# A change to a kernel

A Trainium2 kernel in raw Bass. Each change is traced through the code before it is run; then its result is given, and at the end why.

## The inputs

From the reference program:

~~~python
D_MODEL = 2048
BATCH = 1
SEQ = 512
DEPTH = 1
PLE_DIM = 256
D_CONV = D_MODEL // 2
CONV_K = 3
D_REC = D_MODEL // 2
HG_HEAD_DIM = 128
HG_HEADS = D_REC // HG_HEAD_DIM
HG_VDIM = D_REC // HG_HEADS
CHUNK = 64
EPS = 1e-6
LB_FLOOR = 1e-30
IN_SPLITS = [D_CONV, D_CONV, D_CONV, D_CONV,
             D_REC, D_REC, D_REC, D_REC,
             D_MODEL, D_MODEL]
IN_COLS = sum(IN_SPLITS)
ATTN_WIDTH = D_MODEL // 2
HEAD_DIM_ATTN = 128
N_HEADS_ATTN = ATTN_WIDTH // HEAD_DIM_ATTN
DILATION_PATTERNS = ((128, 1), (512, 4), (2048, 16))
RET_WIDTH = D_MODEL // 2
N_HEADS_RET = 4
RET_V_DIM = RET_WIDTH // N_HEADS_RET
RET_QK_DIM = RET_V_DIM // 2
RET_CHUNK = 128
MIX_WIDTH = ATTN_WIDTH + RET_WIDTH
IN_SPLIT_SIZES = (ATTN_WIDTH, ATTN_WIDTH, ATTN_WIDTH, ATTN_WIDTH,
                  N_HEADS_RET * RET_QK_DIM, N_HEADS_RET * RET_QK_DIM, RET_WIDTH, RET_WIDTH)
IN_PROJ_WIDTH = sum(IN_SPLIT_SIZES)
NORM_EPS = 1e-6
MASK_VALUE = -1e30
_drawn_inputs = setup_inputs
def setup_inputs(seed=0):
    out = dict(first_inputs(seed))
    for name, value in second_inputs(seed + 1).items():
        if name != "x":
            out[name + "_2"] = value
    return out
def setup_inputs(seed=0):
    import zlib
    import numpy as np
    out = dict(_drawn_inputs(seed))
    spreads = {}
    factors = {'norm_mix_g': 3.964,
     'hg_norm_g': 8.0,
     'ple_norm_g': 8.0,
     'final_norm_g': 2.703,
     'norm_gain_2': 8.0,
     'b_ada_2': 3.572,
     'final_gain_2': 2.844}
    for name, (base, spread) in spreads.items():
        noise = np.random.default_rng([zlib.crc32(name.encode()), seed]).standard_normal(out[name].shape)
        drawn = base * np.exp(spread * noise) if base else spread * noise
        out[name] = __import__('jax').numpy.asarray(drawn.astype(out[name].dtype))
    for name, factor in factors.items():
        out[name] = (out[name] * factor).astype(out[name].dtype)
    return out
~~~

## The kernel

This version passes the check below. Parts that the changes do not touch are left out, as marked.

~~~python
from collections import deque
import numpy as np
import concourse.bass as bass
from concourse import mybir
F32 = mybir.dt.float32
F32R = mybir.dt.float32r
F16 = mybir.dt.float16
U16 = mybir.dt.uint16
ALU = mybir.AluOpType
ACT = mybir.ActivationFunctionType
S = 512
D = 2048
# ... lines 13 to 29 left out
class Signal:
    def __init__(self, nc, name, by=1):
        self.sem, self.by, self.n, self.at = nc.alloc_semaphore(name), by, 0, {}
    def step(self, *events):
        self.n += self.by
        for e in events:
            assert e not in self.at, e
            self.at[e] = self.n
        return self.by
# ... lines 39 to 41 left out
    def wait_ge(self, signal, value):
        if self.met.get(signal, 0) < value:
            self.e.wait_ge(signal.sem, value)
            self.met[signal] = value
# ... lines 46 to 49 left out
def write_out(programs):
    asked = {name: None for name in programs}
    moved = True
    while programs and moved:
        moved = False
        for name in list(programs):
            while True:
                q = asked[name]
                if q is not None and q[1] not in q[0].at:
                    break
                moved = True
                try:
                    asked[name] = programs[name].send(None if q is None else q[0].at[q[1]])
# ... lines 63 to 79 left out
def idle(n):
    for _ in range(n):
        yield
class Turns:
    def __init__(self):
        self.chores, self.specials, self.pace, self.owed = deque(), deque(), 1.0, 0.0
# ... lines 86 to 90 left out
    def after_step(self):
        yield from self.piece(self.chores)
        self.owed += self.pace
# ... lines 94 to 102 left out
class Feed:
    def __init__(self, part):
        self.part, self.n = part, 0
    def upto(self, n):
        while self.n < n:
            self.n += 1
            yield from to_pause(self.part)
GROUPS = []
def _plan():
    cg, bg, xa, za, q, fl, iv, og = [1024 * i for i in range(8)]
    ga, gb = 8192, 10240
# ... lines 114 to 120 left out
    for name, w, nk, c in (("ga", "w_in", 16, ga), ("gb", "w_in", 16, gb), ("wa", "w_a", 8, 0), ("wb", "w_b", 8, 0)):
# ... lines 122 to 139 left out
FIRST = {}
UNITS = []
for _name, _w, _r, _nk, _c in GROUPS:
    FIRST[_name] = len(UNITS)
    for _k in range(0, _nk, 2):
        _row = _r + (_k + 8) % 16 * 128 if _name[0] == "out" else _r + _k * (64 if _name[0] in ("ga", "gb") else 128)
# ... lines 146 to 148 left out
KEPT = range(FIRST["out", 3], FIRST["out", 3] + NKEPT)
LASTU = range(FIRST["out", 3], len(UNITS))
KORDER = list(range(8, 16)) + list(range(8))
SEVEN = range(FIRST["ga", 0], FIRST["wa", 0])
# ... lines 153 to 159 stand in the diff
        return k + 1
    return min(n + AHEAD if n or k else 0, len(UNITS) - 1) + 1
def lo_upto(n, k):
    return hi_upto(n, k) if n < 2 else min(hi_upto(n, k), n + AHEAD + k % 2)
# ... lines 164 to 167 left out
def build(nc, xT, pT, vec, logits, cst, masks, ident, w_in, w_a, w_b, w_o, w_gate, w_proj,
# ... lines 169 to 171 left out
    T, A, V, G, Y = (Engine(e) for e in (nc.tensor, nc.scalar, nc.vector, nc.gpsimd, nc.sync))
    base = 16512
    def sb(name, shape, dt, at):
        return nc.alloc_sbuf_tensor_at(name, [128] + shape, dt, offset=base + at)
# ... lines 176 to 186 left out
    VV = sb("V", [NVEC], F32, C0 + 3072)
# ... lines 188 to 190 left out
    W0 = C0 + 3680 + 4 * NVEC
    KEPT_H = sb("KEPT_H", [NKEPT, 2, 512], F32R, W0 + 32768)
    KEPT_L = sb("KEPT_L", [NKEPT, 2, 512], F32R, W0 + 53248)
    GB = sb("GB", [2, 512], F32, W0 + 90112)
    GN = sb("GN", [512], F32, W0 + 94208)
    def high_of(m):
# ... lines 197 to 204 stand in the diff
    TXH = sb("TXH", [3, 8, 256], F32R, W0)
    TXL = sb("TXL", [3, 8, 256], F32R, W0 + 49152)
    OUT7 = [sb(f"OUT7_{u}", [4, 512], F32, W0 + 32768 + 8192 * u) for u in range(2)]
    def sums_of(m):
        n = m - SEVEN[0]
# ... lines 210 to 212 left out
    def split_free(m):
        if m in SEVEN:
            n = m - SEVEN[0]
            if n < 2:
                return [(xlo, ("t2", 7))]
            return [(dense, ("unit", m - 3 if n > 2 else SEVEN[0] - 1))]
        if m - SEVEN[-1] in (1, 2, 3):
            return [(dense, ("unit", SEVEN[-2])), (lo, SEVEN[-1])]
        if m in KEPT:
            return [(xlo, ("y", KORDER[-1])), (side, ("ao", 7))]
        if m in LASTU:
            return [(dense, ("unit", KEPT[0] - 1))]
        return [(dense, ("unit", m - NSPL))] * (m >= NSPL)
# ... lines 226 to 232 left out
    bank = [nc.alloc_psum_tensor(f"bank{i}", [128, 512], F32) for i in range(8)]
    dense = Signal(nc, "dense_matmuls")
# ... lines 235 to 238 left out
    xlo = Signal(nc, "operand_lo")
# ... lines 240 to 245 left out
    ld = {name: Signal(nc, f"load_{name}", 16) for name in
          ("vec", "log", "idn", "msk", "x0", "x1", "x2", "x4", "x7", "x11", "w0", "ya0", "ya1", "ya2", "ya3", "o", "sga0",
           "sga1", "sga2", "sga3", "sgb", "xt0", "xt1", "xt2", "xt3", "p", "cst",
           "ada0", "ada1", "ada2", "ada3", "ada4", "ada5", "ada6", "c0", "c1", "x3_0", "x3_1", "x3_2", "x3_3", "gate", "gain")}
# ... lines 250 to 264 left out
    def take(n, low, high):
        got = [b for b in age if shared[0] or low <= b < high][:n]
# ... lines 267 to 278 left out
    def pe_dense(name, xh, xl, ready, swap=False, kmap=None, fed=False, cols=slice(0, 512)):
        nk = NK[name]
        mine = take(4, 0, NDENSE)
        banks[name] = mine
        gone = [held[b] for b in mine]
        for i, b in enumerate(mine):
            held[b] = (free_by(name), (name, i))
        for k in range(nk):
            n = FIRST[name] + k // 2
            wh, wl = high_of(n), low_of(n)
            if fed and k == 0:
                work = [(0, i, (j,)) for j in range(3) for i in range(4)]
            elif fed and k == 1:
                work = [(1, i, (0, 1, 2)) for i in range(4)]
            else:
                work = [(k - k % 2 + j, i + k % 2 * 2, (0, 1, 2)) for i in range(2) for j in range(2)]
            for q, i, parts in work:
                kk = kmap[q] if kmap else q
                b = mine[i]
                c = slice(i * 128, i * 128 + 128)
                if swap:
                    pairs = [(xh[:, kk, c], wh[:, q % 2]), (xl[:, kk, c], wh[:, q % 2]),
                             (xh[:, kk, c], wl[:, q % 2])]
                else:
                    pairs = [(wh[:, q % 2, c], xh[:, kk]), (wh[:, q % 2, c], xl[:, kk]),
                             (wl[:, q % 2, c], xh[:, kk])]
                for j in parts:
                    l, r = pairs[j]
                    if j == 0:
                        T.wait_ge(hi, (yield hi, n if n or q else "first"))
                        T.wait_ge(xhi, (yield xhi, (ready, kk)))
                        if q == 0 and gone[i]:
                            T.wait_ge(gone[i][0], (yield gone[i]))
                    if j == 1:
                        T.wait_ge(xlo, (yield xlo, (ready, kk)))
                    if j == 2:
                        T.wait_ge(lo, (yield lo, n if n or q else "first"))
                    first, final = q == 0 and j == 0, q == nk - 1 and j == 2
                    ins = nc.tensor.matmul(bank[b][:, cols], l, r[:, cols], start=first, stop=final)
                    done = [(name, i)] * (j == 2 and q == nk - 1)
                    done += [("unit", n)] * (j == 2 and k % 2 == 1 and (q, i) == work[-1][:2])
                    if done:
                        ins.then_inc(dense.sem, dense.step(*done))
            if name[0] == "z" and k == 15:
                pe_turns.rest(2)
            yield from pe_turns.after_step()
    made = {"hi": 0, "lo": 0, "load": 0}
    def act_dense(name, feed=None, ahead=2):
        for k in range(NK[name]):
            n = FIRST[name] + k // 2
            while made["hi"] < hi_upto(n, k):
# ... lines 330 to 341 left out
                if m in SEVEN:
                    u = (m - SEVEN[0]) % 3
                    nc.scalar.copy(WH7[u][:, 0:3], raw_blocks(m)[:, 0:3]).then_inc(hi.sem, hi.step(("plain", m)))
                    A.wait_ge(dve, (yield dve, ("s4", m)))
                    nc.scalar.copy(WH7[u][:, 3:7], sums_of(m)[:, :, :]).then_inc(hi.sem, hi.step(m))
# ... lines 347 to 411 left out
    def load_unit():
# ... lines 413 to 415 left out
        if m >= NRAW:
            Y.wait_ge(lo, (yield lo, m - NRAW))
            if 0 <= m - NRAW - FIRST["qr", 0] < 8:
                Y.wait_ge(dve, (yield dve, ("bq", 2 * (m - NRAW - FIRST["qr", 0]) + 1)))
# ... lines 420 to 445 left out
    def seven_pe(name):
        mine = take(7, 0, 8)
        banks[name] = mine
        gone = [held[b] for b in mine]
        for i, b in enumerate(mine):
            held[b] = (ev_d if i else ev_a, (name, i))
        for u in range(8):
# ... lines 453 to 455 left out
            T.wait_ge(xlo, (yield xlo, ("t2", u)))
            for i, which in enumerate(PRODUCTS):
                right_high, right_low = token_block(which, u)
                made_by = ("plain", n) if SLOT[which] < 3 else n
                T.wait_ge(hi, (yield hi, made_by))
                T.wait_ge(lo, (yield lo, made_by))
                if u == 0 and gone[i]:
                    T.wait_ge(gone[i][0], (yield gone[i]))
# ... lines 464 to 479 left out
    def seven_out_dve(name):
        out = OUT7[gate_index(name) % 2]
        product = {which: bank[banks[name][i]][:, :].rearrange("p (j t) -> p j t", j=2) for i, which in enumerate(PRODUCTS)}
        at = {which: (name, i) for i, which in enumerate(PRODUCTS)}
        V.wait_ge(ev_a, (yield ev_a, at["11"]))
        V.wait_ge(dense, (yield dense, at["s2"]))
        nc.vector.tensor_tensor(quarter(out, 1, 0), product["s2"], quarter(out, 0, 0), ALU.subtract
                                ).then_inc(ev_d.sem, ev_d.step(at["s2"]))
        nc.vector.tensor_tensor(quarter(out, 0, 0), quarter(out, 0, 0), product["12"], ALU.add
                                ).then_inc(ev_d.sem, ev_d.step(at["12"]))
        V.wait_ge(dense, (yield dense, at["s1"]))
        V.wait_ge(ev_d, (yield ev_d, at["s2"]))
        nc.vector.tensor_tensor(quarter(out, 0, 1), quarter(out, 1, 0), product["s1"], ALU.add
                                ).then_inc(ev_d.sem, ev_d.step((name, "u4")))
        nc.vector.tensor_tensor(quarter(out, 1, 0), quarter(out, 1, 0), product["s3"], ALU.subtract
                                ).then_inc(ev_d.sem, ev_d.step(at["s3"]))
        V.wait_ge(ev_d, (yield ev_d, at["s3"]))
        nc.vector.tensor_tensor(quarter(out, 1, 1), quarter(out, 1, 0), product["s1"], ALU.add
                                ).then_inc(ev_d.sem, ev_d.step(at["s1"]))
        V.wait_ge(dense, (yield dense, at["s4"]))
        nc.vector.tensor_tensor(quarter(out, 0, 1), product["s4"], quarter(out, 0, 1), ALU.subtract
                                ).then_inc(ev_d.sem, ev_d.step(at["s4"]))
        V.wait_ge(dense, (yield dense, at["22"]))
        nc.vector.tensor_tensor(quarter(out, 1, 0), quarter(out, 1, 0), product["22"], ALU.subtract
                                ).then_inc(ev_d.sem, ev_d.step(at["22"]))
# ... lines 505 to 525 left out
    def token_sums_dve():
# ... lines 527 to 530 left out
        def split(k):
# ... lines 532 to 534 left out
            nc.vector.tensor_tensor(TXL[:, :, k], HF[k % 2][:, 3:6], TXH[:, :, k].bitcast(F32), ALU.subtract
                                    ).then_inc(xlo.sem, xlo.step(("t", k)))
        def split_second(k):
            V.wait_ge(xhi, (yield xhi, ("t2", k)))
            nc.vector.tensor_tensor(XL[:, k, SECOND_HALF], T2[:, k], XH[:, k, SECOND_HALF].bitcast(F32),
                                    ALU.subtract).then_inc(xlo.sem, xlo.step(("t2", k)))
        for u in range(8):
            t = HF[u % 2]
            if u > 1:
                V.wait_ge(xlo, (yield xlo, ("t", u - 2)))
# ... lines 545 to 567 left out
    def token_sums_act():
        yield from idle(7)
        A.wait_ge(dve, (yield dve, ("o", 7)))
        def split_second(k):
            A.wait_ge(dense, (yield dense, ("unit", FIRST["og", 1] + k // 2)))
# ... lines 573 to 586 left out
    def weight_sums_dve(m):
        blocks, sums = raw_blocks(m), sums_of(m)
        V.wait_ge(raw[m % NRAW], (yield raw[m % NRAW], m))
        if m - SEVEN[0] == 2:
            V.wait_ge(dense, (yield dense, ("unit", SEVEN[0] - 1)))
        elif m - SEVEN[0] in (0, 1):
            V.wait_ge(xlo, (yield xlo, ("t", 7)))
# ... lines 594 to 603 left out
    def ones_sum(out, src, event=None, start=True, stop=True):
# ... lines 605 to 649 left out
    YA = sb("YA", [8, 512], F32, W0 + 49152)
# ... lines 651 to 663 left out
    ATD = AT[:, :].rearrange("p (c x) -> p c x", x=128)
# ... lines 665 to 685 left out
    def feed_raw_dve():
        V.wait_ge(ld["vec"], (yield ld["vec"], 0))
        for k in range(16):
            V.wait_ge(xhi, (yield xhi, ("raw", k)))
            nc.vector.scalar_tensor_tensor(
                out=XL1[:, k], in0=X0[:, k], scalar=vcol("mix_g", k), in1=XH1[:, k].bitcast(F32),
                op0=ALU.mult, op1=ALU.subtract).then_inc(xlo.sem, xlo.step(("raw", k)))
# ... lines 693 to 706 left out
    def feed_h_dve():
        for k in range(17):
            if k < 16:
                V.wait_ge(dve, (yield dve, ("r0", "r")))
                V.wait_ge(xhi, (yield xhi, ("raw", k)))
                V.wait_ge(xlo, (yield xlo, ("raw", k)))
                nc.vector.tensor_tensor(X0[:, k], X0[:, k], R0[:, :], ALU.mult
                                        ).then_inc(dve.sem, dve.step(("nrm", k)))
            if k > 0:
                V.wait_ge(xhi, (yield xhi, ("h", k - 1)))
                nc.vector.scalar_tensor_tensor(
                    out=XL[:, k - 1], in0=X0[:, k - 1], scalar=vcol("mix_g", k - 1),
                    in1=XH[:, k - 1].bitcast(F32), op0=ALU.mult, op1=ALU.subtract
                    ).then_inc(xlo.sem, xlo.step(("h", k - 1)))
# ... lines 721 to 775 left out
    def forget_act(half):
        c0 = 4 * half
        yield
        if not half:
            yield from idle(5)
            A.wait_ge(xlo, (yield xlo, ("h", 7)))
# ... lines 782 to 831 left out
    def forget_dve(half):
# ... lines 833 to 835 left out
        else:
            V.wait_ge(dve, (yield dve, ("r0", "r")))
            V.wait_ge(xhi, (yield xhi, ("h", 3)))
            V.wait_ge(xlo, (yield xlo, ("h", 3)))
        for i in range(4):
            V.wait_ge(dense, (yield dense, (("fl", half), i)))
            src = bank[banks["fl", half][i]][:, :]
            if half:
                nc.vector.tensor_copy(LF[:, i], src).then_inc(ev_d.sem, ev_d.step((("fl", half), i)))
# ... lines 845 to 1021 left out
    def hgrn_dve(i, hh):
        half = hh // 4
        lf, kk, q, r = LF[:, i], KK[:, i], Q[:, i], RR[:, :]
        def take_diagonal():
# ... lines 1026 to 1032 left out
            for y in range(0, 128, 32):
                rows = slice(y, y + 32)
                msk = MASK[rows, 0, rows].unsqueeze(1).broadcast_to([32, 4, 32])
                src = b[rows, 0:192].rearrange("p (c t) -> p c t", c=4)[:, :, 0:32]
                ins = nc.vector.copy_predicated(ATD[rows, :, rows], msk, src)
            ins.then_inc(dve.sem, dve.step(("take", hh, 0)))
        def take_pairs():
# ... lines 1040 to 1042 left out
            for y in range(0, 128, 32):
                rows = slice(y, y + 32)
                msk = MASK[rows, 1, y + 1:y + 32:2].unsqueeze(1).broadcast_to([32, 4, 16])
                src = b[rows, 0:192].rearrange("p (c t) -> p c t", c=4)[:, :, 32:48]
                ins = nc.vector.copy_predicated(ATD[rows, :, y + 1:y + 32:2], msk, src)
            ins.then_inc(dve.sem, dve.step(("take", hh, 1)))
        def take_within(lev):
            h = 1 << (lev - 1)
            at = 256 if lev in (3, 5) else 0
            src = bank[banks["prod", hh, lev]][:, at:at + 256].rearrange("p (c n x) -> p c n x", c=4, x=h)
# ... lines 1053 to 1057 left out
        def take_across(lev):
# ... lines 1059 to 1062 left out
            for odd in range(2):
                for p in range(2):
                    if lev == 6:
                        y, rows, cols, at = 64 * p + 32 * odd, slice(64 * p, 64 * p + 32), 64 * p + 32, 0
                    else:
                        y, rows, cols, at = 64 * odd + 32 * p, slice(32 * p, 32 * p + 32), 64, 64
                    src = b[y:y + 32, at:at + 2 * w].rearrange("p (c t) -> p c t", c=2)
                    dst = ATD[rows, odd::2, cols:cols + w]
# ... lines 1071 to 1184 left out
    def hgrn_sp(hh):
        yield from idle(7)
        yield from turn_keys(Y, nc.sync, hh, keys_turned, BLOCKS[:8])
        yield
        yield from idle(8)
        yield from turn_head(Y, nc.sync, hh, o_turned, BLOCKS[:8])
        yield
    YH = sb("YH", [8, 512], F32R, W0)
    YL = sb("YL", [8, 512], F32R, W0 + 16384)
# ... lines 1194 to 1196 left out
    ASX = [sb(f"ASX{u}", [4, 512], F32, W0 + at) for u, at in enumerate((81920, 32768, 24576))]
# ... lines 1198 to 1200 left out
    ya_dram = nc.dram_tensor("ya_dram", [128, 8, 512], F32, kind="Internal").ap()
    o_dram = nc.dram_tensor("o_dram", [128, 8, 512], F32, kind="Internal").ap()
    gates_dram = nc.dram_tensor("gates_dram", [128, 32, 512], F32, kind="Internal").ap()
    def conv_dve(half):
        for i in range(4):
            j = 4 * half + i
            V.wait_ge(ev_d, (yield ev_d, (("xa", half), i)))
            nc.vector.tensor_scalar(YA[:, j], CGB[:, i, 0:512], vcol("conv", j), None, ALU.mult
                                    ).then_inc(dve.sem, dve.step(("conv0", j)))
            V.wait_ge(dve, (yield dve, ("conv0", j)))
            nc.vector.scalar_tensor_tensor(out=YA[:, j], in0=CGB[:, i, 1:513], scalar=vcol("conv", 8 + j),
                                           in1=YA[:, j], op0=ALU.mult, op1=ALU.add
# ... lines 1213 to 1215 left out
            nc.vector.scalar_tensor_tensor(out=YA[:, j], in0=CGB[:, i, 2:514], scalar=vcol("conv", 16 + j),
                                           in1=YA[:, j], op0=ALU.mult, op1=ALU.add
# ... lines 1218 to 1232 left out
    def silu_dve(name, dst, ready=()):
        for i in range(4):
# ... lines 1235 to 1239 left out
            if name[0] == "og":
# ... lines 1241 to 1243 left out
                nc.vector.scalar_tensor_tensor(out=dst[i], in0=dst[i], scalar=vcol("hg_g", j), in1=tmp,
                                               op0=ALU.mult, op1=ALU.mult).then_inc(dve.sem, dve.step(("silu", name, i)))
            else:
                V.wait_ge(ready[i][0], (yield ready[i]))
# ... lines 1248 to 1269 stand in the diff
    M_MADE = [(dve, ("m", j)) for j in range(16)]
    def load_c(q):
        nc.sync.dma_start(c_row(q), crow[:, 512 * q:512 * q + 512].partition_broadcast(128)
# ... lines 1273 to 1275 left out
    def ada_row(n):
        u = n % NADA
        return AST[:, u] if u < 3 else ASX[sum(n >= z for z in ADA_ZONES)][:, u - 3]
    def ada_loaded(n):
        return ld[f"ada{n % NADA}"]
    def load_ada(n):
        if n >= NADA:
            Y.wait_ge(dve, (yield dve, ("ada", n - NADA)))
        if n >= ADA_ZONES[0]:
            Y.wait_ge(xlo, (yield xlo, ("o", 7)))
        if n >= ADA_ZONES[1]:
            Y.wait_ge(dense, (yield dense, (("wa", 3), 3)))
        nc.sync.dma_start(ada_row(n), w_ada[n]).then_inc(ada_loaded(n).sem, ada_loaded(n).step(n))
    def ada_sp():
        Y.wait_ge(dense, (yield dense, ("unit", SEVEN[-1])))
        load_c(0)
        for n in range(NADA):
# ... lines 1293 to 1295 left out
        for n in range(NADA, 192):
            yield from load_ada(n)
            if n in (48 + NADA, 96 + NADA):
                load_c(n // 48 + 1)
            yield
    def c_act(q):
        A.wait_ge(ld[f"c{q % 2}"], (yield ld[f"c{q % 2}"], q))
        if q:
            A.wait_ge(dve, (yield dve, ("c", q - 1)))
        else:
            A.wait_ge(dve, (yield dve, ("silu", ("og", 1), 3)))
# ... lines 1307 to 1312 stand in the diff
            yield
    def c_dve(q):
# ... lines 1315 to 1320 stand in the diff
            V.wait_ge(ada_loaded(n), (yield ada_loaded(n), n))
            V.wait_ge(dve, (yield dve, ("c", n // 48)))
            nc.vector.tensor_tensor_reduce(ada_row(n), ada_row(n), c_row(n // 48), 1.0, 0.0, ALU.mult, ALU.add,
# ... lines 1324 to 1338 left out
    PR = sb("PR", [2, 512], F32, W0 + 40960)
    AC = sb("AC", [2, 512], F32, W0 + 45056)
    GT = sb("GT", [4, 512], F32, W0 + 81920)
# ... lines 1342 to 1350 left out
    def load_xt(i):
        Y.wait_ge(xlo, (yield xlo, ("m", 4 * i + 3)))
# ... lines 1353 to 1361 left out
    def feed_g_dve():
        for k in range(17):
            if k < 16:
# ... lines 1365 to 1367 left out
                else:
                    V.wait_ge(xhi, (yield xhi, ("g", k - 4)))
                    V.wait_ge(xlo, (yield xlo, ("g", k - 4)))
                nc.vector.tensor_tensor(GT[:, k % 4], X1[:, k], NN[:, 1], ALU.mult
                                        ).then_inc(dve.sem, dve.step(("gn", k)))
            if k > 0:
                V.wait_ge(xhi, (yield xhi, ("g", k - 1)))
                nc.vector.scalar_tensor_tensor(
                    out=XL[:, k - 1], in0=GT[:, (k - 1) % 4], scalar=vcol("ple_g", k - 1),
                    in1=XH[:, k - 1].bitcast(F32), op0=ALU.mult, op1=ALU.subtract
                    ).then_inc(xlo.sem, xlo.step(("g", k - 1)))
                yield
    def feed_xg_act():
        A.wait_ge(dve, (yield dve, "gf"))
        for k in range(16):
            A.wait_ge(dve, (yield dve, ("x2", k)))
            A.wait_ge(dense, (yield dense, ("unit", FIRST["gate", 3] + k // 2)))
# ... lines 1385 to 1387 left out
    def feed_xg_dve():
        V.wait_ge(dve, (yield dve, "gf"))
        for k in range(16):
            V.wait_ge(xhi, (yield xhi, ("xg", k)))
            nc.vector.scalar_tensor_tensor(
                out=XL[:, k], in0=X1[:, k], scalar=GF[:, k:k + 1], in1=XH[:, k].bitcast(F32),
                op0=ALU.mult, op1=ALU.subtract).then_inc(xlo.sem, xlo.step(("xg", k)))
            yield
    def feed_h2_act():
        A.wait_ge(dve, (yield dve, "mod"))
        for k in range(16):
            A.wait_ge(dve, (yield dve, ("h2n", k)))
            A.wait_ge(dense, (yield dense, ("unit", FIRST["qr", 0] + k // 2)))
# ... lines 1401 to 1403 left out
    def feed_h2_dve():
        for k in range(17):
            if k < 16:
# ... lines 1407 to 1411 left out
                else:
                    V.wait_ge(xhi, (yield xhi, ("h2", k - 4)))
                    V.wait_ge(xlo, (yield xlo, ("h2", k - 4)))
# ... lines 1415 to 1417 left out
            if k > 0:
                V.wait_ge(xhi, (yield xhi, ("h2", k - 1)))
                nc.vector.scalar_tensor_tensor(
                    out=XL[:, k - 1], in0=GT[:, (k - 1) % 4], scalar=MOD[:, k - 1:k],
                    in1=XH[:, k - 1].bitcast(F32), op0=ALU.add, op1=ALU.subtract
                    ).then_inc(xlo.sem, xlo.step(("h2", k - 1)))
# ... lines 1424 to 1427 left out
    def rows_of(feed, n):
        for i in range(1, n + 1):
            yield from feed.upto(i)
            yield
# ... lines 1432 to 1439 left out
    def spill_sp():
        for k in range(16):
            if k % 4 == 3:
                Y.wait_ge(dve, (yield dve, ("x3", k)))
                nc.sync.dma_start(x3_dram[:, k - 3:k + 1], X1[:, k - 3:k + 1]
                                  ).then_inc(spilled.sem, spilled.step(k))
            if k == 15:
                Y.wait_ge(dve, (yield dve, "mod"))
# ... lines 1448 to 1451 left out
    YY = sb("Y", [16, 512], F32, W0 + 32768)
# ... lines 1453 to 1516 left out
    def three(b, high, low, right_high, right_low, start=True, stop=True):
        nc.tensor.matmul(b, high, right_high, start=start, stop=False)
        nc.tensor.matmul(b, high, right_low, start=False, stop=False)
# ... lines 1520 to 1825 left out
    def attention_sp(h):
        for u in range(2):
            yield from idle(3 if u else 5)
            Y.wait_ge(dve, (yield dve, ("atr", h, 2 * u)))
            Y.wait_ge(dve, (yield dve, ("atr", h, 2 * u + 1)))
            Y.wait_ge(side, (yield side, ("ao", h - 1) if h else ("rv", 3, 1)))
# ... lines 1832 to 1860 left out
    def feed_y_act():
        for k in KORDER:
            A.wait_ge(dve, (yield dve, ("gated", k)))
            A.wait_ge(dense, (yield dense, ("unit", FIRST["z", 4] + k // 2)))
            nc.scalar.copy(XH[:, k], YY[:, k]).then_inc(xhi.sem, xhi.step(("y", k)))
            yield
    def feed_y_dve():
        for k in KORDER:
            V.wait_ge(xhi, (yield xhi, ("y", k)))
            nc.vector.tensor_tensor(XL[:, k], YY[:, k], XH[:, k].bitcast(F32), ALU.subtract
                                    ).then_inc(xlo.sem, xlo.step(("y", k)))
            yield
    y_feed = {"act": Feed(feed_y_act()), "dve": Feed(feed_y_dve())}
    def pe():
        shared[0] = True
        turns = pe_turns
# ... lines 1877 to 1880 left out
        yield from pe_dense(("fl", 0), XH1, XL1, "raw", fed=True)
        yield from turns.finish(turns.specials)
        for half in range(2):
            if half:
                yield from pe_dense(("fl", 1), XH, XL, "h")
                yield from turns.finish(turns.specials)
            yield from pe_dense(("q", half), XH, XL, "h", fed=not half)
            shared[0] = False
            yield from pe_dense(("iv", half), XH, XL, "h", swap=True)
            for i in range(4):
                turns.specials.append(hgrn_pe(i, 4 * half + i))
            for name in ("cg", "xa", "bg", "za"):
                yield from pe_dense((name, half), XH, XL, "h")
        yield from pe_dense(("og", 0), XH, XL, "h")
        yield from pe_dense(("og", 1), XH, XL, "h")
        yield from turns.finish(turns.specials)
        shared[0] = True
        for name in ("ga", "gb"):
# ... lines 1899 to 1905 stand in the diff
            yield from pe_dense(("wo", g), XH, XL, "m", fed=g == 0)
        for g in range(4):
            yield from pe_dense(("proj", g), PH, PL, "p")
# ... lines 1909 to 1914 left out
        for g in range(4):
            yield from pe_dense(("gate", g), XH, XL, "g", fed=True)
        turns.specials.append(second_norm_pe())
        yield from pe_dense(("qr", 0), XH, XL, "xg")
        yield from turns.finish(turns.specials)
        yield from pe_dense(("kr", 0), XH, XL, "h2")
        shared[0] = False
        for half in range(2):
            yield from pe_dense(("vr", half), XH, XL, "h2", swap=True)
# ... lines 1924 to 1927 left out
        for half in range(2):
            yield from pe_dense(("qa", half), XH, XL, "h2")
            while half and left:
                yield from turns.piece(turns.specials)
            yield from pe_dense(("ka", half), XH, XL, "h2")
            yield from pe_dense(("va", half), XH, XL, "h2", swap=True)
# ... lines 1934 to 1936 left out
        for zb in ZBASE:
            yield from pe_dense(("z", zb), XH, XL, "h2")
# ... lines 1939 to 1946 left out
        for g in range(3):
            yield from pe_dense(("out", g), XH, XL, "y", kmap=KORDER, fed=True)
        yield from pe_dense(("out", 3), XH, XL, "y", kmap=KORDER, fed=True, cols=EARLY)
# ... lines 1950 to 1953 left out
    def second_norm_pe():
# ... lines 1955 to 1957 left out
        for n, key in enumerate(keys):
            age.remove(banks[key])
            age.insert(n, banks[key])
        for n, key in enumerate(keys[:2]):
# ... lines 1962 to 1976 left out
    def late_dense_pe():
        b, was = special_bank("late", dve, ("o1", 3))
        T.wait_ge(was[0], (yield was))
        for q in range(16):
            kk, m = KORDER[q], FIRST["out", 3] + q // 2
# ... lines 1982 to 2012 left out
    def act_program():
        turns = act_turns
# ... lines 2015 to 2019 left out
        for half in range(2):
# ... lines 2021 to 2025 left out
            turns.chores.append(work)
            yield from act_dense(("q", half), None if half else h_feed["act"])
            yield from turns.finish(turns.chores)
            for i in range(4):
# ... lines 2030 to 2032 left out
                else:
                    A.wait_ge(xlo, (yield xlo, ("h", 15)))
# ... lines 2035 to 2053 left out
            yield from silu_act(("za", half), SILU_BEFORE)
        turns.chores.append(token_sums_act())
        yield from act_dense(("og", 0))
        yield from silu_act(("og", 0), SILU_BEFORE)
# ... lines 2058 to 2074 stand in the diff
            yield from act_dense(("wa", g), None if g else ya_feed, 4)
        m_feed = Feed(split_act("m", XH, M, M_MADE, O_GONE))
# ... lines 2077 to 2085 stand in the diff
                A.wait_ge(dve, (yield dve, ("ada", ADA_ZONES[1] - 1)))
                A.wait_ge(xlo, (yield xlo, ("o", 7)))
                A.wait_ge(dense, (yield dense, (("wb", 3), 3)))
                for k in range(2):
                    nc.scalar.copy(PH[:, k], PR[:, k]).then_inc(xhi.sem, xhi.step(("p", k)))
            for i in range(4):
                j = 4 * g + i
                A.wait_ge(ev_d, (yield ev_d, (("wo", g), i)))
                if j == 0:
                    dst = AC[:, 0]
                    A.wait_ge(xlo, (yield xlo, ("o", 7)))
                else:
                    dst = GT[:, i]
# ... lines 2099 to 2102 left out
                nc.scalar.activation(dst, X1[:, j], ACT.Square).then_inc(act.sem, act.step(("sq1", j)))
        yield from turns.finish(turns.specials)
        turns.pace = 1.0
        for g in range(4):
# ... lines 2107 to 2113 left out
            if g == 0:
                yield from rsqrt_act("r_ple", NN[:, 0], NN[:, 1])
                turns.specials.append(rows_of(g_feed["act"], 16))
        for g in range(4):
            if g == 3:
                turns.specials.append(idle(2))
                turns.specials.append(rows_of(xg_feed["act"], 12))
            yield from act_dense(("gate", g), g_feed["act"])
            for i in range(4):
# ... lines 2123 to 2125 left out
                else:
                    A.wait_ge(xlo, (yield xlo, ("g", 12 + i)))
# ... lines 2128 to 2130 left out
            if g < 3:
                turns.chores.append(squares_act(g))
                continue
            yield from turns.finish(turns.chores)
# ... lines 2135 to 2174 left out
        for half in range(2):
# ... lines 2176 to 2183 left out
            for name, dst in (("ka", K), ("va", Vt)):
# ... lines 2185 to 2240 left out
    def squares_act(g):
        for j in range(4 * g, 4 * g + 4):
            A.wait_ge(dve, (yield dve, ("x2", j)))
            for u in range(2):
                scale = vcol("fin_g", j) if u else 1.0
                if j == 0:
                    A.wait_ge(side, (yield side, ("r_ple", "sum")))
                    dst = AC[:, u]
                else:
# ... lines 2250 to 2252 left out
                    dst = SQ2[:, u]
# ... lines 2254 to 2341 left out
    def last_stores_sp():
        for k, n in ((0, 1), (1, 1), (2, 2), (4, 2), (6, 2), (8, 2), (10, 2), (12, 2), (14, 1), (15, 1)):
            Y.wait_ge(dve, (yield dve, ("out", 13 if k == 12 else k)))
            nc.sync.dma_start(ov[:, k:k + n], XO[:, k:k + n]).then_inc(stored.sem, stored.step(("early", k)))
        Y.wait_ge(act, (yield act, ("o1", "first")))
        nc.sync.dma_start(ot[:, 0:256], OT[:, 0:256]).then_inc(stored.sem, stored.step(("late", 0)))
        Y.wait_ge(dve, (yield dve, ("o1", 3)))
        nc.sync.dma_start(ot[:, 1536:2048], OT[:, 1536:2048]).then_inc(stored.sem, stored.step(("late", 3)))
        Y.wait_ge(act, (yield act, ("o1", 1)))
        Y.wait_ge(dve, (yield dve, ("o1", 2)))
        nc.sync.dma_start(ot[:, 256:1536], OT[:, 256:1536]).then_inc(stored.sem, stored.step(("late", 1)))
    def second_norm_act():
# ... lines 2354 to 2363 left out
        yield from rows_of(h2_feed["act"], 6)
    def second_norm_dve():
# ... lines 2366 to 2392 left out
        yield from rows_of(h2_feed["dve"], 6)
# ... lines 2394 to 2397 left out
    def dve_program():
        turns = dve_turns
# ... lines 2400 to 2406 left out
        for half in range(2):
# ... lines 2408 to 2412 left out
            turns.chores.append(work)
            yield from dve_dense(("q", half), None if half else h_feed["dve"])
            yield from turns.finish(turns.chores)
# ... lines 2416 to 2431 left out
            turns.chores.append(conv_dve(half))
            yield from dve_dense(("bg", half))
            yield from turns.finish(turns.chores)
            for i in range(4):
# ... lines 2436 to 2438 left out
                nc.vector.tensor_tensor(YA[:, j], YA[:, j], bank[banks["bg", half][i]][:, :], ALU.mult
                                        ).then_inc(ev_d.sem, ev_d.step((("bg", half), i)))
            yield from dve_dense(("za", half))
            yield from silu_dve(("za", half), [YA[:, 4 * half + i] for i in range(4)],
                                [(ev_d, (("bg", half), i)) for i in range(4)])
        turns.chores.append(token_sums_dve())
        yield from dve_dense(("og", 0))
        yield from silu_dve(("og", 0), [O[:, i] for i in range(4)])
# ... lines 2447 to 2462 stand in the diff
            yield from dve_dense(("wa", g), None if g else ya_feed, 4)
            for i in range(4):
                V.wait_ge(dense, (yield dense, (("wa", g), i)))
                V.wait_ge(ld[f"sga{g}"], (yield ld[f"sga{g}"], 0))
                nc.vector.tensor_tensor(M[:, 4 * g + i], M[:, 4 * g + i], bank[banks["wa", g][i]][:, :], ALU.mult
                                        ).then_inc(ev_d.sem, ev_d.step((("wa", g), i)))
        m_feed = Feed(split_dve("m", XL, M, XH, 16))
# ... lines 2470 to 2475 stand in the diff
                V.wait_ge(dense, (yield dense, (("wb", g), i)))
                V.wait_ge(ld["sgb"], (yield ld["sgb"], g))
                nc.vector.tensor_tensor(SG[:, i], SG[:, i], bank[banks["wb", g][i]][:, :], ALU.mult
                                        ).then_inc(ev_d.sem, ev_d.step((("wb", g), i)))
                V.wait_ge(ev_d, (yield ev_d, (("wb", g), i)))
                V.wait_ge(ev_d, (yield ev_d, (("wa", g), i)))
# ... lines 2482 to 2487 stand in the diff
            if g == 0:
                for k in range(2):
                    V.wait_ge(xhi, (yield xhi, ("p", k)))
                    V.wait_ge(dve, (yield dve, ("ada", ADA_ZONES[1] - 1)))
                    nc.vector.tensor_tensor(PL[:, k], PR[:, k], PH[:, k].bitcast(F32), ALU.subtract
                                            ).then_inc(xlo.sem, xlo.step(("p", k)))
# ... lines 2494 to 2502 left out
        turns.pace = 1.0
        yield from modulation_dve()
        for g in range(4):
            yield from dve_dense(("proj", g))
            if g == 0:
                yield from rsqrt_dve("r_ple", 1.0 / D, NN[:, 0], NN[:, 1], NN[:, 2])
                turns.specials.append(rows_of(g_feed["dve"], 16))
# ... lines 2510 to 2515 left out
        for g in range(4):
            if g == 3:
                turns.specials.append(idle(2))
                turns.specials.append(rows_of(xg_feed["dve"], 12))
# ... lines 2520 to 2522 left out
            for i in range(4):
# ... lines 2524 to 2529 left out
                V.wait_ge(xlo, (yield xlo, ("g", j)))
# ... lines 2531 to 2561 left out
        for zb in ZBASE:
            if zb == 4:
                turns.chores.append(idle(5))
                turns.chores.append(rows_of(y_feed["dve"], 7))
# ... lines 2566 to 2568 left out
            if zb == 4:
                yield from turns.finish(turns.specials)
                turns.chores.clear()
# ... lines 2572 to 2577 left out
            turns.chores.append(z_rest_dve(zb))
            if zb == 4:
                yield from turns.finish(turns.chores)
# ... lines 2581 to 2596 left out
    def pool_program():
# ... lines 2598 to 2625 left out
        G.wait_ge(xlo, (yield xlo, ("h2", 15)))
# ... lines 2627 to 2643 left out
    def sp():
        turns = sp_turns
# ... lines 2646 to 2670 left out
        def spill_ya():
            yield from idle(4)
            Y.wait_ge(dve, (yield dve, ("silu", ("za", 1), 3)))
            nc.sync.dma_start(ya_dram, YA[:, :, :]).then_inc(ya_spilled.sem, ya_spilled.step(0))
            yield
        def spill_heads():
            yield from idle(2)
            Y.wait_ge(dve, (yield dve, ("silu", ("og", 1), 3)))
            nc.sync.dma_start(o_dram, O[:, :, :]).then_inc(o_spilled.sem, o_spilled.step(0))
            yield
        turns.chores.append(spill_ya())
        yield from sp_dense(("og", 0))
        yield from sp_dense(("og", 1))
        yield from turns.finish(turns.specials)
        def reload_ya():
# ... lines 2686 to 2705 stand in the diff
            Y.wait_ge(dve, (yield dve, ("ada", ADA_ZONES[0] - 1)))
            load_gate(ld["sgb"], 0, SG[:, :, :], 4)
            yield
        def next_gate(g):
            yield
            Y.wait_ge(ev_d, (yield ev_d, (("wb", g - 1), 3)))
            load_gate(ld["sgb"], g, SG[:, :, :], 4 + g)
            yield
        turns.chores.append(spill_heads())
        for name in ("ga", "gb"):
            for g in range(4):
                if name == "gb" and g == 3:
                    turns.chores.append(reload_ya())
# ... lines 2719 to 2730 stand in the diff
        yield from load_xt(0)
        yield from load_xt(1)
        def load_rest():
            yield from idle(5)
            yield from load_xt(2)
# ... lines 2736 to 2746 stand in the diff
        turns.pace = 1.0
        for name in ("proj", "gate"):
            for g in range(4):
                yield from sp_dense((name, g))
# ... lines 2751 to 2764 left out
        Y.wait_ge(side, (yield side, ("ao", 7)))
        Y.wait_ge(spilled, (yield spilled, 15))
# ... lines 2767 to 2769 left out
        Y.wait_ge(gate_row, (yield gate_row, 0))
# ... lines 2771 to 2778 left out
        Y.wait_ge(stored, stored.n)
        Y.wait_ge(spilled, spilled.n)
# ... lines 2781 to 2793 left out
def kernel(**inputs):
# ... lines 2795 to 2804 left out
    arrays = {
        "xT": np.ascontiguousarray(i["x"][0].T), "pT": np.ascontiguousarray(i["p"][0, 0].T),
# ... lines 2807 to 2821 left out
~~~

## The check

Each version is built for the chip and then run in the instruction-level simulator with its race detector on. The run must end, and the outputs must be finite and agree with the reference within bounds. A version can fail by a data race, a semaphore race, a deadlock, NaN or inf, wrong values, a read of memory that it has not written, or a refusal by the build. The simulator fills memory that was never written with NaN and refuses most reads of bytes that still belong to an earlier tile.

## Change 1, to the kernel above

~~~diff
--- before.py
+++ after.py
@@ -153,7 +153,8 @@
 PRODUCTS = ("11", "12", "s2", "s3", "s1", "s4", "22")
 SLOT = {"11": 0, "12": 1, "22": 2, "s3": 3, "s1": 4, "s2": 5, "s4": 6}
 FIRST_HALF, SECOND_HALF = slice(0, 256), slice(256, 512)
-NADA, ADA_PACE = 7, 1.6
+NADA = 7
+YPLACE = [j // 2 + 4 * (j % 2) for j in range(8)]
 ADA_ZONES = (28, 98)
 def hi_upto(n, k):
     if n < 2:
@@ -197,8 +198,8 @@
         return KEPT_H[:, m - KEPT[0]] if m in KEPT else WH[:, m % NSPL]
     def low_of(m):
         return KEPT_L[:, m - KEPT[0]] if m in KEPT else WL[:, m % NSPL]
-    WH7 = [sb(f"WH7_{u}", [7, 256], F32R, at) for u, at in enumerate((W0 + 24576, W0 + 80896, 16384))]
-    WL7 = [sb(f"WL7_{u}", [7, 256], F32R, at) for u, at in enumerate((W0 + 73728, W0 + 92160, 23552))]
+    WH7 = [sb(f"WH7_{u}", [7, 256], F32R, at) for u, at in enumerate((W0 + 80896, W0 + 24576, 16384))]
+    WL7 = [sb(f"WL7_{u}", [7, 256], F32R, at) for u, at in enumerate((W0 + 92160, W0 + 73728, 23552))]
     SUMS = [sb(f"SUMS{u}", [4, 256], F32, at) for u, at in enumerate((W0 + 88064, 30720))]
     HF = [sb(f"HF{u}", [6, 256], F32, at) for u, at in enumerate((W0 + 81920, W0 + 24576))]
     T2 = sb("T2", [8, 256], F32, W0 + 73728)
@@ -1248,22 +1249,23 @@
                 nc.vector.tensor_tensor(dst[i], dst[i], tmp, ALU.mult
                                         ).then_inc(dve.sem, dve.step(("silu", name, i)))
     SILU_BEFORE = {("za", 1): ("za", 0), ("og", 0): ("za", 1), ("og", 1): ("og", 0)}
-    def split_act(tag, dst, src, made_by, gone=None):
-        for k in range(len(made_by)):
+    def split_act(tag, dst, src, made_by, gone=None, place=None):
+        for k in place or range(len(made_by)):
             A.wait_ge(made_by[k][0], (yield made_by[k]))
             if gone:
                 A.wait_ge(gone[k][0], (yield gone[k]))
             nc.scalar.copy(dst[:, k], src[:, k]).then_inc(xhi.sem, xhi.step((tag, k)))
             yield
-    def split_dve(tag, dst, src, high, n):
-        for k in range(n):
+    def split_dve(tag, dst, src, high, n, gone=None, place=None):
+        for k in place or range(n):
             V.wait_ge(xhi, (yield xhi, (tag, k)))
-            if tag == "ya" and k > 3:
-                V.wait_ge(dense, (yield dense, ("unit", SEVEN[-1])))
+            if gone:
+                V.wait_ge(gone[k][0], (yield gone[k]))
             nc.vector.tensor_tensor(dst[:, k], src[:, k], high[:, k].bitcast(F32), ALU.subtract
                                     ).then_inc(xlo.sem, xlo.step((tag, k)))
             yield
     YA_MADE = [(ld[f"ya{j % 4}"], 0) for j in range(8)]
+    YL_GONE = [(dense, ("unit", FIRST["gb", 3] + 2 * (j % 4) + 1 if j < 4 else SEVEN[-3])) for j in range(8)]
     O_MADE = [(ld["o"], 0)] * 8
     GATES_GONE = [(dense, ("unit", SEVEN[-1]))] * 8
     O_GONE = [(dense, ("unit", FIRST["wb", 3] + j // 2)) for j in range(8)] + GATES_GONE
@@ -1307,6 +1309,7 @@
         A.use(SIG)
         nc.scalar.activation(SGT[:, :], c_row(q), ACT.Sigmoid).then_inc(act.sem, act.step(("c", q)))
     def ada_act():
+        yield from idle(3)
         for n in range(192):
             if n in (0, 4, 70, 118):
                 yield from c_act((n + 46) // 48)
@@ -1315,6 +1318,7 @@
         V.wait_ge(act, (yield act, ("c", q)))
         nc.vector.tensor_tensor(c_row(q), c_row(q), SGT[:, :], ALU.mult).then_inc(dve.sem, dve.step(("c", q)))
     def ada_dve():
+        yield from idle(6)
         for n in range(192):
             if n in (0, 20, 80, 130):
                 yield from c_dve((n + 40) // 48)
@@ -1899,7 +1903,7 @@
             for g in range(4):
                 yield from seven_pe((name, g))
         for g in range(4):
-            yield from pe_dense(("wa", g), YH, YL, "ya", fed=g == 0)
+            yield from pe_dense(("wa", g), YH, YL, "ya", kmap=YPLACE, fed=g == 0)
         for g in range(4):
             yield from pe_dense(("wb", g), XH, XL, "o")
         for g in range(4):
@@ -2058,17 +2062,17 @@
         yield from act_dense(("og", 1))
         yield from turns.finish(turns.specials)
         yield from silu_act(("og", 1), SILU_BEFORE)
-        ya_feed = Feed(split_act("ya", YH, YA, YA_MADE))
+        ya_feed = Feed(split_act("ya", YH, YA, YA_MADE, place=YPLACE))
         for name in ("ga", "gb"):
             for g in range(4):
                 if name == "gb" and g == 3:
-                    turns.chores.append(idle(7))
-                    turns.chores.append(rows_of(ya_feed, 2))
+                    turns.chores.append(idle(9))
+                    turns.chores.append(rows_of(ya_feed, 4))
                 yield from act_dense((name, g))
                 yield from seven_out_act((name, g))
                 turns.specials.append(seven_gate_act((name, g)))
         turns.specials.append(ada_act())
-        turns.pace = ADA_PACE
+        turns.pace = 1.4
         for g in range(4):
             if g == 1:
                 turns.chores.append(rows_of(Feed(split_act("o", XH, O, O_MADE, GATES_GONE)), 8))
@@ -2077,9 +2081,11 @@
         for g in range(4):
             if g == 3:
                 turns.chores.append(rows_of(m_feed, 16))
+            turns.pace = 0.8 if g == 3 else 1.6
             yield from act_dense(("wb", g))
         yield from m_feed.upto(8)
         for g in range(4):
+            turns.pace = 1.8 if g else 1.2
             yield from act_dense(("wo", g), None if g else m_feed)
             if g == 0:
                 A.wait_ge(ld["p"], (yield ld["p"], 0))
@@ -2447,16 +2453,16 @@
         yield from dve_dense(("og", 1))
         yield from turns.finish(turns.specials)
         yield from silu_dve(("og", 1), [O[:, 4 + i] for i in range(4)])
-        ya_feed = Feed(split_dve("ya", YL, YA, YH, 8))
+        ya_feed = Feed(split_dve("ya", YL, YA, YH, 8, YL_GONE, YPLACE))
         for name in ("ga", "gb"):
             for g in range(4):
                 if name == "gb" and g == 3:
-                    turns.chores.append(idle(7))
-                    turns.chores.append(rows_of(ya_feed, 2))
+                    turns.chores.append(idle(9))
+                    turns.chores.append(rows_of(ya_feed, 4))
                 yield from dve_dense((name, g))
                 yield from seven_out_dve((name, g))
         turns.specials.append(ada_dve())
-        turns.pace = ADA_PACE
+        turns.pace = 1.4
         for g in range(4):
             if g == 1:
                 turns.chores.append(rows_of(Feed(split_dve("o", XL, O, XH, 8)), 8))
@@ -2470,6 +2476,7 @@
         for g in range(4):
             if g == 3:
                 turns.chores.append(rows_of(m_feed, 16))
+            turns.pace = 0.8 if g == 3 else 1.6
             yield from dve_dense(("wb", g))
             for i in range(4):
                 j = 4 * g + i
@@ -2482,6 +2489,7 @@
                 nc.vector.tensor_tensor(M[:, j], M[:, j], SG[:, i], ALU.add).then_inc(dve.sem, dve.step(("m", j)))
         yield from m_feed.upto(8)
         for g in range(4):
+            turns.pace = 1.8 if g else 1.2
             yield from dve_dense(("wo", g), None if g else m_feed)
             if g == 3:
                 yield from turns.finish(turns.specials)
@@ -2686,20 +2694,20 @@
             for k in range(4):
                 yield from idle(3)
                 Y.wait_ge(dense, (yield dense, ("unit", FIRST["gb", 3] + 2 * k + 1)))
-                nc.sync.dma_start(YA[:, k:k + 5:4], ya_dram[:, k:k + 5:4]).then_inc(ld[f"ya{k}"].sem, ld[f"ya{k}"].step(0))
+                nc.sync.dma_start(YA[:, k:k + 5:4], ya_dram[:, 2 * k:2 * k + 2]).then_inc(ld[f"ya{k}"].sem, ld[f"ya{k}"].step(0))
                 yield
         def load_gate(signal, event, dst, n):
             nc.sync.dma_start(dst, gates_dram[:, 4 * n:4 * n + 4]).then_inc(signal.sem, signal.step(event))
         def reload_rest():
             yield
-            Y.wait_ge(xlo, (yield xlo, ("ya", 3)))
+            Y.wait_ge(xlo, (yield xlo, ("ya", YPLACE[6])))
             load_gate(ld["sga0"], 0, M[:, 0:4], 0)
             yield
             for n in (6, 7):
                 Y.wait_ge(gates_spilled[n % 2], (yield gates_spilled[n % 2], n))
             nc.sync.dma_start(O[:, :, :], o_dram).then_inc(ld["o"].sem, ld["o"].step(0))
             yield from idle(4)
-            Y.wait_ge(xlo, (yield xlo, ("ya", 7)))
+            Y.wait_ge(xlo, (yield xlo, ("ya", YPLACE[7])))
             for g in range(1, 4):
                 load_gate(ld[f"sga{g}"], 0, M[:, 4 * g:4 * g + 4], g)
                 yield from idle(4)
@@ -2719,12 +2727,17 @@
                     turns.chores.append(reload_rest())
                 yield from sp_dense((name, g))
         turns.specials.append(ada_sp())
-        turns.pace = ADA_PACE
+        turns.pace = 1.4
         for g in range(4):
             yield from sp_dense(("wa", g))
         for g in range(4):
             if g:
                 turns.chores.append(next_gate(g))
+            if g == 1:
+                Y.wait_ge(xlo, (yield xlo, ("o", 7)))
+                nc.sync.dma_start(PR[:, :, :], pT.rearrange("(k p) s -> p k s", p=128)
+                                  ).then_inc(ld["p"].sem, ld["p"].step(0))
+            turns.pace = 0.8 if g == 3 else 1.6
             yield from sp_dense(("wb", g))
         yield from turns.finish(turns.chores)
         Y.wait_ge(dense, (yield dense, (("wb", 3), 3)))
@@ -2736,11 +2749,10 @@
             yield from idle(4)
             yield from load_xt(3)
         turns.chores.append(load_rest())
+        turns.pace = 1.2
         yield from sp_dense(("wo", 0))
         yield from turns.finish(turns.chores)
-        Y.wait_ge(xlo, (yield xlo, ("o", 7)))
-        nc.sync.dma_start(PR[:, :, :], pT.rearrange("(k p) s -> p k s", p=128)
-                          ).then_inc(ld["p"].sem, ld["p"].step(0))
+        turns.pace = 1.8
         for g in range(1, 4):
             yield from sp_dense(("wo", g))
         yield from turns.finish(turns.specials)
~~~

### Trace

1. Hunks, in order.
- ADA_PACE is removed and YPLACE = [0,4,1,5,2,6,3,7] is added.
- WH7/WL7 slots 0 and 1 exchange addresses.
- split_act and split_dve gain `place`; split_dve gains `gone`; YL_GONE is new.
- ada_act gets idle(3) and ada_dve gets idle(6).
- pe "wa" gets kmap=YPLACE.
- act and dve: ya_feed order, idle 7 to 9, rows 2 to 4, and paces 1.4, 1.6, 0.8, 1.2, 1.8.
- sp: the ya reload takes ya_dram[:, 2k:2k+2], reload_rest waits on YPLACE[6] and YPLACE[7], the PR load moves from after wo 0 to before wb 1, and paces change.

2. Permutation. `YA[:, k:k+5:4]` is slots k and k+4, and the source is blocks 2k and 2k+1. Trip k=0: blocks 0,1 to slots 0,4. k=1: 2,3 to 1,5. k=3: 6,7 to 3,7 (slice 3:8:4). YPLACE[j] = j//2 + 4*(j%2) gives 0,4,1,5,2,6,3,7, the same map. pe_dense takes weight row q with `kk = kmap[q]`, so weight block 6 meets slot 3. Both DMA sides have shape [128,2,512]. Values agree.

3. Names. ADA_PACE is gone from all three uses. The "o", "m" and "y" calls do not pass `place`, and `place or range(...)` then gives the old order. YL_GONE reads FIRST and SEVEN, both module names. The "ya" special case is replaced by `gone`.

4. Does YH overwrite live TXH? YH slot j is W0+2048j; TXH row [a,u] is W0+8192a+1024u. Slots 0..3 cover TXH[0, 2j..2j+1] and slots 4..7 cover TXH[1, 2(j-4)..]. Reload k waits `FIRST["gb", 3] + 2 * k + 1`, and ld ya{j%4} gates the copy. Slot 5 covers u=2,3 and waits unit 3. The same offsets hold between YA and TXL. Covered.

5. Does YL overwrite anything live? YL slots 0..3 are W0+16384..24576, that is TXH[2, 2j..2j+1]; YL_GONE waits unit 2j+1 of gb 3. Slots 4..7 are W0+24576..32768. SEVEN holds 64 units, so SEVEN[-1] is n=63, slot 0; n=62 is slot 2; n=61 is slot 1. After the exchange slot 1's WH7 is W0+24576..31744, last used by n=61 = SEVEN[-3]. That is exactly the wait in YL_GONE. Without the exchange this would race with n=63; with it the line closes the place.

6. First use of the exchanged slots. n=0 now writes W0+80896 and W0+92160, n=1 W0+24576 and W0+73728. T2 and HF live there. split_free gives both n<2 the same `(xlo, ("t2", 7))`, issued after the T2 reads. What else may sit at W0+92160 earlier is left out.

7. Last use. n=63 now lives at W0+80896..88064 and W0+92160..99328. ASX zone 0 (W0+81920) is written by ada_sp, which first waits `("unit", SEVEN[-1])`, as does load_c(0). The first three wa splits wait only SEVEN[-2]; their WH and WL addresses are left out, but a wait on n=62 fits slot 2's region (16384 up), which did not move.

8. Question: split_dve no longer waits SEVEN[-1] for slots above 3, and reload_rest relied on ("ya",7) before loading M. Is M loaded over live TXL? Slots 3 and 7 need ld ya3, whose load waits gb3+7 = SEVEN[-1]. So ("ya",3) and ("ya",7) still imply it. In the new order ("ya",3) is the seventh event, so slots 0,1,2,3 are all read; ("ya",7) is the last.

9. Can the ya waits lock? DVE reaches slot 4 in chore piece 11 of gb 3 and waits PE unit 5. By then DVE is at k=10, unit 5, and has made lo at least through unit 5 for any AHEAD of 1 or more; ACT's hi 5 comes before its own feed step. PE needs nothing later. SP's wait on ("ya",3) falls near wa step 1, while DVE reaches it about k=3, needing about unit 3, inside a short load lead. It stalls without closing a cycle.

10. PR load. PR is W0+40960..45056. The wait `xlo ("o",7)` says both O splits are finished. ASX zone 1 ends at W0+40960 and does not touch it; AC begins at 45056. SP already waits ("o",7) in load_ada for n>=28, and by wb 1 about 56 pieces have run, so no new block arises. ld["p"] still has one step.

11. Self-wait on `("ada", 97)` by DVE after wo 0. Taking one step per k, as act_dense and pe_dense show: 32*1.4 + 24*1.6 + 8*0.8 = 89.6, plus 16*1.2 = 108.8 pieces. idle(6) puts row 97 in piece 104. It is emitted before the wait, with four spare. c_dve has no yield to use pieces up.

12. SP's `("ada", ADA_ZONES[0] - 1)` before SG, row 27. On DVE it is piece 34, reached at wa step index 24 (33.6 after 24 steps); formerly index 17. SP reaches its wait after 16 + 18 pieces from the start of gb 3, about wa index 18. So SP sits blocked while DVE goes on to unit 12, needing lo through about 12+AHEAD-1, so the raw lead must be about four units. SP must also have issued row 27: 25 pieces by then, which suffices if the first seven rows share a piece and does not if each yields. The loop body at 1293 to 1295, sp_dense, AHEAD and NRAW are left out; this stays open as a possible deadlock.

13. The other c waits. c_act(1) at ACT piece 11 needs dve ("c",0), at DVE piece 7; c_dve(1) at row 20 needs an ACT event long past. At the end of wb DVE has done about 83 rows against about 89 or more issued by SP. No cycle there.

14. Weighing. Permutation, YH/YL lifetimes, M and PR all close on printed lines, and the exchange of slots matches YL_GONE exactly. The riskiest new access is YL[4..7] written before SEVEN[-1] ends, closed by the SEVEN[-3] wait with slot 1 at W0+24576. The remaining doubt is step 12, a build-time deadlock resting on unseen lines. The forecast is a pass, with deadlock the next likeliest.

Verdict before the run: it passes the check (chance of passing: 66 in 100).

### Result

The version passed the check. It also gave the right result on a Trainium2 chip.

## Why change 1 passed

A near version failed with a data race:

~~~text
RaceCondition: Single-core race (core 0)
WRITE(M_110) without proper synchronization with prior op READ(YA_91) which is Activation instruction #619, but this WRITE is only synchronized with Activation instructions through #615. The current op is SDMA packets on HWDGE queue of SP (qSPDynamicHW) engines 0,1,2,3,4,5,6,7,8,9,10,11,12,13,14,15 (#413 on engine 0).
Prior Instruction I-12458 : ACT TensorCopy wait:S[load_ya3]>=16 out=[dt.float32r@YH_108_set+1536:[[4096, 128], [1, 512]]] in=[dt.float32@YA_91_set+1536:[[4096, 128], [1, 512]]]  update:S[operand_hi]++1
[cut]
~~~

From that version to this one:

~~~diff
--- before.py
+++ after.py
@@ -2701,5 +2701,5 @@
         def reload_rest():
             yield
-            Y.wait_ge(xlo, (yield xlo, ("ya", YPLACE[3])))
+            Y.wait_ge(xlo, (yield xlo, ("ya", YPLACE[6])))
             load_gate(ld["sga0"], 0, M[:, 0:4], 0)
             yield
~~~

The easiest place to break was the first reload over YA. The old kernel split in the order 0, 1, 2, 3, so `("ya", 3)` was the fourth event and came after slots 0 to 3. With `YPLACE` equal to [0, 4, 1, 5, 2, 6, 3, 7], the fourth event is `YPLACE[3]`, slot 5. Slots 2 and 3 may then still be unread.

The near version waited on that event before `load_gate(ld["sga0"], 0, M[:, 0:4], 0)`. The message names the pair: the SP queue's DMA write to `M_110` against `I-12458`, ACT's copy from `YA_91_set+1536`. That offset is slot 3 at 512 elements a slot. The write was ordered only through ACT #615, while the read is #619.

This version waits on `("ya", YPLACE[6])`, which is `("ya", 3)`, the seventh event. `split_dve` makes it only after `V.wait_ge(xhi, (yield xhi, (tag, k)))`, so ACT's copies and DVE's subtractions of slots 0, 4, 1, 5, 2, 6 and 3 come before the load. The rule comes from the code and the message: a counted event proves only the steps up to it in issue order.

A second tight place also holds. `YL_GONE` waits `SEVEN[-3]` for slots 4 to 7, which fits because the exchange puts n=61 at W0+24576.

The trace in hindsight. The forecast was right. Step 8 decided it: `("ya", 3)` is the seventh event, "so slots 0,1,2,3 are all read", which is what the near version broke. Step 5 closes YL.

Step 7 is false in "wait only SEVEN[-2]": `split_free` returns `(lo, SEVEN[-1])` as well.

On step 6: `GB` (W0+90112 to 94208) and `GN` (W0+94208 to 96256) are printed and overlap WL7 slot 0 at W0+92160 to 99328. Their uses are left out.

Step 3 is false in naming a "y" call: `feed_y_act` and `feed_y_dve` make those events without `split_act` or `split_dve`.

Step 14 is false for slot 7 in "YL[4..7] written before SEVEN[-1] ends": that slot needs `ld["ya3"]`, whose load waits `SEVEN[-1]`, as step 8 says. Only slots 4 and 5 can be written earlier.

Steps 9, 11 and 12 rested in part on left-out scheduling lines. The pass settles step 12's open deadlock doubt for this build, and the chip run gave the right result.

To carry over. When a change permutes the order in which a buffer's slots are consumed, recheck every wait that names one slot's event as proof that several slots are free. It must name the last of those slots in the new order, or one that comes after it, as the reload over YA shows here.
